# A change to a kernel

A Trainium2 kernel in raw Bass. Each change is traced through the code before it is run; then its result is given, and at the end why.

## The inputs

From the reference program:

~~~python
D_MODEL = 2048
BATCH = 1
SEQ = 512
DEPTH = 1
GRID_W = 64
CTX_LEN = 256
MLA_HEADS = 8
MLA_NOPE = 128
MLA_ROPE = 64
MLA_QK_DIM = MLA_NOPE + MLA_ROPE
MLA_V = 128
MLA_Q_RANK = 512
MLA_KV_RANK = 256
NA_HEADS = 8
NA_HEAD_DIM = 128
NA_KH = 8
NA_KW = 16
MLA_OUT = MLA_HEADS * MLA_V
NA_WIDTH = NA_HEADS * NA_HEAD_DIM
MIX_WIDTH = MLA_OUT + NA_WIDTH
IN_MLA = MLA_Q_RANK + MLA_KV_RANK + MLA_ROPE
IN_WIDTH = IN_MLA + 3 * NA_WIDTH
N_EXPERTS = 16
EC_CAPACITY_FACTOR = 2
D_EXPERT = 1024
ROPE_THETA = 10000.0
EPS = 1e-6
Q_BLOCK = 128
N_MOD = 6
MLA_SCALE = MLA_QK_DIM ** -0.5
NA_SCALE = NA_HEAD_DIM ** -0.5
kernel_name = "hybrid_mla_natten_ec_moe_dit"
_drawn_inputs = setup_inputs
def setup_inputs(seed: int = 0) -> dict:
    key = jax.random.key(seed)
    ks = jax.random.split(key, 32)
    f32 = jnp.float32
    D = D_MODEL
    def nrm(k, shape, scale):
        return jax.random.normal(k, shape, f32) * scale
    def gain(k, shape):
        return 1.0 + 0.02 * jax.random.normal(k, shape, f32)
    return {
        "x": nrm(ks[0], (BATCH, SEQ, D), 1.0),
        "c": nrm(ks[1], (BATCH, D), 1.0),
        "ctx": nrm(ks[2], (BATCH, CTX_LEN, D), 1.0),
        "c_ctx": nrm(ks[3], (D,), 1.0),
        "w_mod": nrm(ks[4], (DEPTH, D, N_MOD * D), 0.5 * D ** -0.5),
        "b_mod": nrm(ks[5], (DEPTH, N_MOD * D), 0.01),
        "g_norm1": gain(ks[6], (DEPTH, D)),
        "w_in": nrm(ks[7], (DEPTH, D, IN_WIDTH), D ** -0.5),
        "g_qa": gain(ks[8], (DEPTH, MLA_Q_RANK)),
        "w_qb": nrm(ks[9], (DEPTH, MLA_Q_RANK, MLA_HEADS * MLA_QK_DIM), MLA_Q_RANK ** -0.5),
        "g_kva": gain(ks[10], (DEPTH, MLA_KV_RANK)),
        "w_kvb": nrm(ks[11], (DEPTH, MLA_KV_RANK, MLA_HEADS * (MLA_NOPE + MLA_V)), MLA_KV_RANK ** -0.5),
        "g_q_mla": gain(ks[12], (DEPTH, MLA_QK_DIM)),
        "g_k_mla": gain(ks[13], (DEPTH, MLA_QK_DIM)),
        "g_q_na": gain(ks[14], (DEPTH, NA_HEAD_DIM)),
        "g_k_na": gain(ks[15], (DEPTH, NA_HEAD_DIM)),
        "rpb_na": nrm(ks[16], (DEPTH, NA_HEADS, 2 * NA_KH - 1, 2 * NA_KW - 1), 0.1),
        "g_out_mla": gain(ks[17], (DEPTH, MLA_OUT)),
        "g_out_na": gain(ks[18], (DEPTH, NA_WIDTH)),
        "w_out": nrm(ks[19], (DEPTH, MIX_WIDTH, D), MIX_WIDTH ** -0.5),
        "g_norm2": gain(ks[20], (DEPTH, D)),
        "w_router": nrm(ks[21], (DEPTH, D, N_EXPERTS), D ** -0.5),
        "w_gate": nrm(ks[22], (DEPTH, N_EXPERTS, D, D_EXPERT), D ** -0.5),
        "w_up": nrm(ks[23], (DEPTH, N_EXPERTS, D, D_EXPERT), D ** -0.5),
        "w_down": nrm(ks[24], (DEPTH, N_EXPERTS, D_EXPERT, D), D_EXPERT ** -0.5),
    }
def setup_inputs(seed=0):
    import zlib
    import numpy as np
    out = dict(_drawn_inputs(seed))
    spreads = {}
    factors = {'b_mod': 3.359,
     'g_norm1': 8.0,
     'g_qa': 8.0,
     'g_kva': 8.0,
     'g_q_mla': 8.0,
     'g_k_mla': 8.0,
     'g_q_na': 8.0,
     'g_k_na': 8.0,
     'rpb_na': 8.0,
     'g_out_mla': 8.0,
     'g_out_na': 8.0,
     'g_norm2': 8.0}
    for name, (base, spread) in spreads.items():
        noise = np.random.default_rng([zlib.crc32(name.encode()), seed]).standard_normal(out[name].shape)
        drawn = base * np.exp(spread * noise) if base else spread * noise
        out[name] = __import__('jax').numpy.asarray(drawn.astype(out[name].dtype))
    for name, factor in factors.items():
        out[name] = (out[name] * factor).astype(out[name].dtype)
    return out
~~~

## The kernel

This version passes the check below. Parts that the changes do not touch are left out, as marked.

~~~python
from contextlib import ExitStack
import numpy as np
import concourse.bass as bass
from concourse import mybir
F32 = mybir.dt.float32
F32R = mybir.dt.float32r
U32 = mybir.dt.uint32
ALU = mybir.AluOpType
ACT = mybir.ActivationFunctionType
AX = mybir.AxisListType
P = 128
D = 2048
KD = D // P
SEQ = 512
CTX = 256
TOK = SEQ + CTX
LT = SEQ // P
# ... lines 18 to 39 left out
MODB = D // NB
# ... lines 41 to 56 left out
HALF = D // 2
assert ROWS == NA_KH and P % ROWS == 0
MOD_RING = 6
MOD_K = KD // (2 * MODB)
# ... lines 61 to 65 left out
UNITS = 2 * LT
# ... lines 67 to 90 left out
BLOCK_AT = [SLOTS.index((W_NA + 4 * b, 0)) for b in range(N_BLOCKS)]
# ... lines 92 to 112 left out
def mod_schedule():
    total = sum(slot_time(s) for s in range(MOD_FIRST, MOD_LAST))
    done, at, plan = 0, 0.0, {}
    for s in range(MOD_FIRST, MOD_LAST):
        at += slot_time(s)
        upto = min(MOD_OPS, -int(-MOD_OPS * at // total))
# ... lines 119 to 128 left out
MOD_GROUP = 4
# ... lines 130 to 144 left out
SPLITS = 4
# ... lines 146 to 149 left out
def attention_plan():
    plan = []
    for h in range(HEADS):
        g = h + 1
        proj_a, proj_b, turns_at = (FIRST_A, FIRST_B, FIRST_TURNS) if h == 0 else (PROJ_A, PROJ_B, TURNS)
        for u in range(UNITS):
# ... lines 156 to 181 left out
            at = n - UNITS * 6 - SPLITS
            if 0 <= at <= SPLITS:
                plan += [("split_lo", 0, at - 1)] * (at > 0) + [("split_hi", 0, at)] * (at < SPLITS)
# ... lines 185 to 191 left out
def first_prep(s):
    at = s - BLOCK_AT[5]
    if at < 0:
        return []
    steps = []
    if at in (2, 3):
        steps.append((("ckv_hi", "ckv_lo")[at - 2], 0, 0))
    if at in (4, 5):
        steps.append((("wkv_hi", "wkv_lo")[at - 4], 0, 0))
    if at % 2 == 0 and at // 2 < PREP:
        steps.append(("proj", 0, at // 2))
    i = (at - 3) // 2
    if at >= 3 and at % 2 == 1 and i < PREP:
# ... lines 205 to 220 left out
class Arena:
    def __init__(self, tensor):
        self.tensor = tensor
    def take(self, at, *dims):
        at = int(at)
        n = int(np.prod(dims))
        flat = self.tensor[:, at:at + n]
        if len(dims) == 1:
            return flat
        names = "abc"[:len(dims)]
        sizes = dict(zip(names[1:], dims[1:]))
        return flat.rearrange(f"p ({' '.join(names)}) -> p {' '.join(names)}", **sizes)
def build_layer(nc, t, out):
    ctx = ExitStack()
    with ctx:
# ... lines 236 to 239 left out
        def sem(name):
            return ctx.enter_context(nc.semaphore(name))
# ... lines 242 to 247 left out
        x1_d = [dram(f"x1_d{i}", (SEQ, HALF)) for i in range(2)]
        K = 256
        arena = Arena(sb("arena", [P, ARENA_KB * K]))
        arena_at = nc.sbuf_base - 4 * ARENA_KB * K
        def own(name, at, *dims, dt=F32R):
            return nc.alloc_sbuf_tensor_at(name, [P, *dims], dt, offset=arena_at + 4 * int(at))[:]
# ... lines 254 to 301 left out
        na_k_hi, na_k_lo = ([own(f"na_k{x}{i}", (64 + 7 * i + at) * K, NA_KEYS + CTX) for i in range(2)] for x, at in (("h", 0), ("l", 3.5)))
        na_q_hi, na_q_lo = ([own(f"na_q{x}{i}", a * K, SEQ) for i, a in enumerate(at)] for x, at in (("h", (78, 90)), ("l", (92, 94))))
# ... lines 304 to 319 left out
        gated = [arena.take((136 + 2 * i) * K, NB) for i in range(2)]
        x1T = [arena.take((140 + 2 * i) * K, 4, P) for i in range(2)]
        junk_d = arena.take(144 * K, NB)
        lgT = arena.take(146 * K, 2, P)
        x1 = arena.take(160 * K, LT, D)
        gate2_b = x1[:, 0, :]
        moe_w = [arena.take(16 * s * K, 4, F_EXP) for s in SLOT_AT]
        moe_wd = [arena.take(16 * s * K, 8, NB) for s in SLOT_AT]
        moe_row = [arena.take(16 * s * K, 2 * D) for s in SLOT_AT]
        moe_two = [arena.take(16 * s * K, 4 * D) for s in SLOT_AT[0:RING:2]]
        acc = [arena.take((16 * SLOT_AT[ACC_SLOTS[i // 2]] + 8 * (i % 2)) * K, D) for i in range(LT)]
        act_on = [arena.take(16 * SLOT_AT[ACC_SLOTS[0]] * K, F_EXP)] + [arena.take(156 * K, F_EXP)] * (PAIRS - 1)
        xsT = arena.take(144 * K, KD, P)
        y_sb = [arena.take((152 + 2 * i) * K, NB) for i in range(2)]
# ... lines 334 to 340 stand in the diff
        lead_mask = arena.take(148 * K, LT, SEQ)
        junk_lead = [arena.take((144 + 2 * i) * K, SEQ) for i in range(2)]
        cst = sb("cst", [P, CONSTS + 2 * KD * 2 + UNITS * HEADS])
        def const(name, *dims):
            at, n = CONST_AT[name]
            flat = cst[:, at:at + n]
            return flat if len(dims) < 2 else flat.rearrange("p (a b) -> p a b", b=dims[1])
        modcol = cst[:, CONSTS:CONSTS + 2 * KD * 2].rearrange("p (k c) -> p k c", c=2)
        o_ss = cst[:, CONSTS + 2 * KD * 2:CONSTS + 2 * KD * 2 + UNITS * HEADS].rearrange("p (a b) -> p a b", b=HEADS)
        actT = cst[:, CONSTS_KEPT:CONSTS_KEPT + KF * P].rearrange("p (k n) -> p k n", n=P)
        ident, sel = const("ident"), const("sel")
        cos2, sin2 = const("cos2", LT, ROPE), const("sin2", LT, ROPE)
        g1, g2, gqa, gkva, gq_b, gkt_b = (const(n) for n in ("g1", "g2", "gqa", "gkva", "gq_b", "gkt_b"))
        gk_nope, gq_nope, gqn, gkn, gout = (const(n) for n in ("gk_nope", "gq_nope", "gqn", "gkn", "gout"))
        bcol, bcol2 = const("bcol"), const("bcol2")
        slot_no, token_no = const("slot_no"), const("token_no", LT, 2)
# ... lines 357 to 369 left out
        member = brow[:].rearrange("p (t s) -> p t s", s=P)
        modrow = sb("modrow", [P, NB])
        w_router = const("cos2", KD, N_EXP)
        w_route = const("sin2", KD, N_EXP)
        st = sb("st", [P, 128])
        rope_t = sb("rope_t", [P, 2, ROPE])
        kpe_eps = sb("kpe_eps", [P, AT])
        lbrow = sb("lbrow", [1, N_EXP])
        lbias = sb("lbias", [P, N_EXP])
        logits = sb("logits", [P, LT, N_EXP])
        probs_r = sb("probs_r", [P, LT, N_EXP])
        picked_t = logits
        slot_t = rope_t[:, 0, :].rearrange("p (a b) -> p a b", b=N_EXP)
# ... lines 383 to 390 stand in the diff
        n_ss, n_ms, n_rs = (st[:, a:a + 8] for a in (26, 34, 42))
        q_ss, q_ms, q_rs = (st[:, a:a + 8] for a in (50, 58, 66))
        k_ss, k_ms, k_rs = (st[:, a:a + 2] for a in (74, 76, 78))
        mx, mx2, nmx = st[:, 80:82], st[:, 82:84], st[:, 84:86]
        lsum, rinv = st[:, 86:90], st[:, 90:94]
        g_ss, g_ms, g_rs = (st[:, a:a + 8] for a in (94, 102, 110))
        e_ss = sb("e_ss", [P, LT, MODB])
        e_sum, e_ms, e_rs, e_inv = (st[:, a:a + 4] for a in (0, 4, 8, 20))
        r_mx, r_nmx, r_sum, r_inv = (st[:, a:a + 2] for a in (12, 14, 16, 18))
        SM = ps("SM", [P, 1024])
        SN = ps("SN", [P, 512])
        TM = ps("TM", [P, 1024])
        TN = ps("TN", [P, 512])
        MJ = ps("MJ", [P, 512])
        TR = ps("TR", [P, 512])
        POOL6 = [SM[:, 0:512], SM[:, 512:1024], SN[:], TM[:, 0:512], TM[:, 512:1024], TN[:]]
        def bank(n):
            return POOL6[n % 6]
        def y_bank(n):
            return (MJ[:], TR[:])[n] if n < 2 else bank(n - 2)
# ... lines 411 to 456 left out
        e_sqd, e_sumd, e_msd, e_rsd = (sem(n) for n in ("e_sqd", "e_sumd", "e_msd", "e_rsd"))
        lg_step, lg_exp, lg_rec, lg_aff, at_full, at_free = (
            sem(n) for n in ("lg_step", "lg_exp", "lg_rec", "lg_aff", "at_full", "at_free"))
        out_done = sem("out_done")
        LEAD_FROM = 2
        RANKED = LEAD_FROM + LT + 2 * LT
        REST_FROM = RANKED + 2
        ALL_FROM = LEAD_FROM + LT + 1
        top_step, x1_scaled = sem("top_step"), sem("x1_scaled")
        member_set, ix_full = sem("member_set"), sem("ix_full")
        moe_in = [sem(f"moe_in{i}") for i in range(PRE - 4)] + load_in
        moe_used, blocks_done = sem("moe_used"), sem("blocks_done")
        gate2_full, gate2_set, sum_gated, pay_set = sem("gate2_full"), sem("gate2_set"), sem("sum_gated"), sem("pay_set")
# ... lines 470 to 477 stand in the diff
            if w >= W_KV and w % 4 == 3:
                eng.wait_ge(acc_full, first_acc(w) + tiles_of(w))
            elif w == 3:
                eng.wait_ge(acc_full, LT)
            else:
                eng.wait_ge(w_used, w - w // 4 + 1)
        def wait_spilled(eng, count):
            for i in range(3):
                eng.wait_ge(spilled[i], 16 * len(range(i, count, 3)))
        def w_part(w, part):
            n = KQ * (Q_RANK if w < W_KV else KV_N if w < W_NA else NB)
            return slice(part * n // 2, (part + 1) * n // 2) if w > W_KV else slice(0, n)
        def w_parts(w):
# ... lines 491 to 496 left out
        def x1_block(nb, tile):
            return x1_d[nb // 2][tile * P:(tile + 1) * P, nb % 2 * NB:nb % 2 * NB + NB]
# ... lines 499 to 512 left out
        LAST_SUM = (SM[:, 0:NB], SM[:, NB:2 * NB], SN[:], TN[:])
        block = ctx.enter_context(nc.Block())
        @block.sync
        def _(sp):
# ... lines 517 to 540 left out
            def load_mod(m):
# ... lines 542 to 544 left out
                if mod_is_row(mb) and kq == 0:
# ... lines 546 to 550 left out
                    sp.dma_start(brow[0:1, :], t["b_mod"][:, bass.ts(2 * MODB + mb, NB)]).then_inc(brow_in, 16)
# ... lines 552 to 619 left out
            for p in range(2, 2 * MODB):
                sp.wait_ge(y_full, LT * (p - 1))
                load_w_out(p)
                if p >= 3 and p % 2:
# ... lines 624 to 627 left out
                    for tile in range(LT):
                        sp.dma_start(x1_block(nb, tile), x1[:, tile, cols]).then_inc(x1_out, 16)
# ... lines 630 to 654 left out
        def _(pe):
# ... lines 656 to 664 left out
            def mod_columns(pos):
# ... lines 666 to 670 left out
                for i in range(4):
                    mm = pe.matmul(MJ[:, 2 * i:2 * i + 2], moda_sum[:, i * P:(i + 1) * P], sel[:, 0:2], start=True, stop=True)
# ... lines 673 to 697 left out
            pe.matmul(TR[:, 0:CTX], ones[:], sqsum[:, SEQ:TOK], start=True, stop=True).then_inc(ss_step, 1)
# ... lines 699 to 701 left out
            for tile in range(AT):
                mm = pe.matmul(MJ[:, 8 + tile:9 + tile], rowsum[0:1, tile * P:(tile + 1) * P], ones[0:1, 0:1], start=True, stop=True)
# ... lines 704 to 706 left out
            for tile in range(AT):
                pe.wait_ge(diag_set, tile + 1)
                dst = RSTD_BANK[:, tile * P:(tile + 1) * P] if tile < LT else TR[:, (tile - LT) * P:(tile - LT + 1) * P]
# ... lines 710 to 726 left out
            def turn(n):
# ... lines 728 to 736 left out
                for i, block_in in enumerate(src):
                    mm = pe.transpose(TR[:, i * P:(i + 1) * P], block_in, ident[:])
                mm.then_inc(tq_full, 1)
            def combine(q):
# ... lines 741 to 743 left out
                for j in range(MOD_GROUP):
                    mm = pe.matmul(MJ[32 * j:32 * j + 32, :], ones[:, 0:32], modacc[(MOD_GROUP * q + j) % len(modacc)], start=True, stop=True)
                mm.then_inc(mc_full, 1)
            def turn_sums(q):
                pe.wait_ge(mc_free, mod_sums_at(q))
                for i in range(4):
                    mm = pe.transpose(MJ[:, i * P:(i + 1) * P], modrow[:, i * P:(i + 1) * P], ident[:])
                mm.then_inc(mc_full, 1)
            def project_prep(g, i):
# ... lines 753 to 760 left out
                if i < LT:
                    for k in range(Q_RANK // P):
                        mm = pe.matmul(MJ[:, 0:QK], cqT[:, k, i * P:(i + 1) * P], wq[g % 2][:, k, :],
                                       start=(k == 0), stop=(k == Q_RANK // P - 1))
                else:
# ... lines 766 to 768 left out
                    for k in range(KV_RANK // P):
                        pe.matmul(MJ[:, 0:NOPE + VD], ckv_hi[:, k, rows], wkv_hi[g % 2][:, k, :], start=(k == 0), stop=False)
                        pe.matmul(MJ[:, 0:NOPE + VD], ckv_hi[:, k, rows], wkv_lo[g % 2][:, k, :], start=False, stop=False)
                        mm = pe.matmul(MJ[:, 0:NOPE + VD], ckv_lo[:, k, rows], wkv_hi[g % 2][:, k, :], start=False, stop=(k == KV_RANK // P - 1))
                mm.then_inc(mj_full, 1)
            def turn_prep(g, i):
# ... lines 775 to 783 left out
                pe.transpose(TR[:, 0:P], m_nrm[:, i % 3, 0:NOPE], ident[:])
                pe.transpose(TR[:, P:2 * P], m_nrm[:, i % 3, NOPE:NOPE + 2 * ROPE], ident[:]).then_inc(tr_full, 1)
# ... lines 786 to 821 left out
            def scores(h, u):
# ... lines 823 to 848 left out
                else:
# ... lines 850 to 855 left out
                    for dst, keys in ((SN[:, 0:WIN], slice(tile * P, tile * P + WIN)), (SN[:, WIN:WIN + CTX], slice(NA_KEYS, NA_KEYS + CTX))):
# ... lines 857 to 863 left out
            def turn_probs(h, u):
# ... lines 865 to 871 left out
                for j in range(chunks):
                    mm = pe.transpose(dst[:, j * P:(j + 1) * P], src[:, j * P:(j + 1) * P], ident[:])
# ... lines 874 to 886 left out
            def turn_out(h, u):
                n = UNITS * h + u
                pe.wait_ge(o_set, n + 1)
                pe.transpose(OT[u % 2], o_sb[:, n % 2, :], ident[:]).then_inc(ot_full, 1)
# ... lines 891 to 927 left out
            def turn_x1(nb, tile):
# ... lines 929 to 934 left out
                for i in range(4):
                    k = 4 * nb + i
                    mm = pe.transpose(TR[:, i * P:(i + 1) * P], x1[:, tile, k * P:(k + 1) * P], ident[:])
                mm.then_inc(xt_full, 1)
            def route(nb, tile):
# ... lines 940 to 943 left out
                for i in range(4):
                    k = 4 * nb + i
                    mm = pe.matmul(MJ[32 * i:32 * i + N_EXP, tile * P:(tile + 1) * P], w_route[:, k, :], x1T[r % 2][:, i, :],
# ... lines 947 to 955 left out
            def keep_clock(n):
                for i in range(n):
                    pe.matmul(TM[:, NB:NB + P], ident[:], ones[:], start=True, stop=True)
            def shift_part():
# ... lines 960 to 962 left out
                for k in range(KD):
                    mm = pe.matmul(MJ[0:1, 128:128 + N_EXP], shift2[:, k:k + 1], w_router[:, k, :], start=(k == 0), stop=(k == KD - 1))
                mm.then_inc(few_full, 1)
            def spread_shift():
                pe.wait_ge(few_set, 1)
                pe.matmul(MJ[:, 160:160 + N_EXP], ones[0:1, :], lbrow[:], start=True, stop=True).then_inc(few_full, 1)
            def turn_aff(tile):
# ... lines 970 to 973 left out
                pe.transpose(AFF[tile % 2][0:N_EXP, 0:P], probs_r[:, tile, 0:N_EXP], ident[:]).then_inc(at_full, 1)
# ... lines 975 to 999 left out
            def spread_lead(tile):
# ... lines 1001 to 1003 left out
                for e in range(2):
                    mm = pe.transpose(LEAD[e][:, tile * P:(tile + 1) * P], lead_p[:, tile, e:e + 1].broadcast_to([P, P]), ident[:])
                mm.then_inc(few_full, 1)
            def count_lead():
                pe.wait_ge(few_set, RANKED + 1)
                flat = lead_t.rearrange("p a b -> p (a b)")
                for i in range(LT):
                    mm = pe.matmul(SN[:, 2 * i:2 * LT], ones[:] if i else tri[:], flat[:, 0:2 * (LT - i)], start=(i == 0), stop=(i == LT - 1))
                mm.then_inc(few_full, 1)
            def turn_picked():
                pe.wait_ge(few_set, REST_FROM + 1)
                for tile in range(LT):
                    mm = pe.transpose(SN[:, tile * N_EXP:(tile + 1) * N_EXP], picked[:, tile * P:(tile + 1) * P], ident[0:N_EXP, 0:N_EXP])
# ... lines 1017 to 1021 left out
                    mm = pe.matmul(TN[:, i * N_EXP:LT * N_EXP], ones[:] if i else tri[:], flat[:, 0:(LT - i) * N_EXP],
                                   start=(i == 0), stop=(i == LT - 1))
                mm.then_inc(few_full, 1)
            join_logits(LT - 1)
            spread_lead(0)
            spread_lead(1)
            turn_aff(LT - 2)
            spread_lead(2)
            keep_clock(5)
            spread_lead(3)
            turn_aff(LT - 1)
            keep_clock(48)
            count_lead()
            keep_clock(4)
# ... lines 1036 to 1059 stand in the diff
                    pe.wait_ge(mt_set, pair)
                pe.wait_ge(xt2_free, 16 * pair + max(4 * (q - 1), 0))
# ... lines 1062 to 1068 stand in the diff
                    mm.then_inc(xt2_full, 1)
                    return
                for i in range(4):
                    k = 4 * q + i
                    for tile in range(LT):
# ... lines 1074 to 1085 stand in the diff
                if pair == 1:
                    pe.wait_ge(member_set, 3)
                for tile in range(LT):
                    mm = pe.matmul(TR[:, 0:N_EXP], member[:, tile, :], probs_r[:, tile, :], start=(tile == 0), stop=(tile == LT - 1))
                mm.then_inc(ix_full, 1)
            def turn_member(pair):
                pe.wait_ge(xt2_free, KD * (pair + 1))
                for tile in range(LT):
                    mm = pe.transpose(MJ[:, tile * P:(tile + 1) * P], member[:, tile, :], ident[:])
                mm.then_inc(mt_full, 1)
            def spread(pair, b, lo, hi):
                if lo == 0:
                    if b == 0:
                        pe.wait_ge(mt_set, pair + 1)
                    pe.wait_ge(y_low, 4 * pair + b + 1)
                for tile in range(lo, hi):
# ... lines 1102 to 1104 left out
                    rows, dst = memberT[:, tile * P:(tile + 1) * P], (SN, TN)[m % 2][:]
# ... lines 1106 to 1121 left out
                mm.then_inc(moe_used, 1)
            def spread_last():
                pe.wait_ge(y_done, 4 * PAIRS)
                for tile in range(LT):
                    if tile >= 2:
                        pe.wait_ge(acc_done, 16 * (PAIRS - 1) + LT * (MODB - 2) + tile + 1)
                    pe.matmul(LAST_SUM[tile], memberT[:, tile * P:(tile + 1) * P].bitcast(F32), y_sb[(MODB - 1) % 2],
                              start=True, stop=True).then_inc(add_full, 1)
            def spread_gate2(j):
                if j == 0:
                    pe.wait_ge(acc_done, 16 * (PAIRS - 1))
                if j >= 2:
                    pe.wait_ge(gate2_set, j - 1)
                row = slice(P // MOD_GROUP * j, P // MOD_GROUP * j + 1)
# ... lines 1136 to 1142 stand in the diff
                    pe.wait_ge(act_done, 2 * pair + q + 1)
                    if pair:
                        pe.wait_ge(at2_free, 2 * pair)
                        pe.wait_ge(acc_done, 16 * pair)
                    for i in range(4):
                        f = 4 * q + i
                        mm = pe.transpose(SN[:, i * P:(i + 1) * P] if q == 0 else TN[:, i * P:(i + 1) * P],
                                          act_on[pair][:, f * P:(f + 1) * P], ident[:])
                    mm.then_inc(at2_full, 1)
            def down(pair, i):
                n = PIECES * pair + KD + i
                if i < 2:
                    pe.wait_ge(at2_free, 2 * pair + i + 1)
                pe.wait_ge(moe_signal(n), moe_count(n))
                w = moe_wd[moe_slot(n)]
                b = i // 2
                for j in range(4):
                    f = 4 * (i % 2) + j
                    for e in range(2):
                        mm = pe.matmul(GU[b][64 * e:64 * e + CAP, :], actT[:, f, 64 * e:64 * e + CAP], w[:, 2 * j + e, :],
                                       start=(f == 0), stop=(f == KF - 1))
                mm.then_inc(moe_used, 1)
            for pair in range(PAIRS):
                more = pair + 1 < PAIRS
                for k in range(KD):
                    if pair == 0 and k == 0:
                        gather_first(0)
                        gather_first(1)
                    pe.wait_ge(xt2_free, KD * pair + k + 1)
# ... lines 1172 to 1185 stand in the diff
                        spread_gate2(k // 2 - 2)
                    if k == (12 if pair else 14):
                        turn_member(pair)
                    if pair == 0 and k == 15:
                        rows_of(0)
                if more:
                    gather(pair + 1, 0)
                turn_act(pair, more)
                if more:
                    gather(pair + 1, 1)
                for i in range(KF):
                    down(pair, i)
                    if more and i == (1 if pair else 0):
                        gather(pair + 1, 2)
# ... lines 1200 to 1207 left out
        def _(sc):
# ... lines 1209 to 1211 left out
            sc.activation(cexp[:], ccol[:], ACT.Exp, scale=-1.0).then_inc(c_step, 1)
# ... lines 1213 to 1218 left out
            def high(w, part=0):
# ... lines 1220 to 1224 left out
                sc.activation(w_hi[w % 2][:, cols], w_raw[w % 3][:, cols], ACT.Copy).then_inc(w_high, 1)
# ... lines 1226 to 1229 left out
            sc.copy(rstd_b[:, SEQ:TOK], TR[:, 0:CTX]).then_inc(rb_copied, 1)
# ... lines 1231 to 1264 left out
            def turned(n):
                sc.wait_ge(tq_full, n + 1)
                if n < LT:
                    for i in range(4):
                        last = sc.activation(cqT[:, i, n * P:(n + 1) * P], TR[:, i * P:(i + 1) * P], ACT.Copy, scale=gqa[:, i:i + 1])
                    last.then_inc(tq_free, 1)
                elif n < Q_ACC:
                    tile = n - LT
                    for i in range(2):
                        last = sc.activation(ckvT[:, i, tile * P:(tile + 1) * P], TR[:, i * P:(i + 1) * P], ACT.Copy, scale=gkva[:, i:i + 1])
                    last.then_inc(tq_free, 1)
                else:
# ... lines 1277 to 1283 left out
                    sc.activation(stage[j % 3], TR[:], ACT.Copy, scale=gain[:, 0:1]).then_inc(tq_free, 1)
# ... lines 1285 to 1287 left out
            def high_latents():
                sc.wait_ge(mod_step, MOD_OPS)
                sc.activation(ckv_hi, ckvT, ACT.Copy).then_inc(kv_high, 1)
            def high_wkv(g):
# ... lines 1292 to 1296 left out
                sc.activation(wkv_hi[g % 2], wkv[g % 2], ACT.Copy).then_inc(kv_high, 1)
            def square_prep(g, i):
                m = PREP * g + i
                sc.wait_ge(mj_full, m + 1)
                if i < LT:
                    sc.copy(m_nrm[:, i % 3, 0:QK], MJ[:, 0:QK]).then_inc(mj_taken, 1)
                else:
                    sc.copy(m_kv[g % 2][:, i - LT, :], MJ[:, 0:NOPE + VD]).then_inc(mj_taken, 1)
# ... lines 1305 to 1339 left out
            def softmax_exp(h, u):
# ... lines 1341 to 1344 left out
                if u % 2 == 0:
                    c = 4 * (h % 2) + tile
                    sc.wait_ge(m_rsd, PREP * h + tile + 1)
                    sc.activation(probs_m.rearrange("p (a b) -> p a b", b=KEYS_2), SM_KEYS, ACT.Exp, bias=nmx[:, 0:1], scale=q_rs[:, c:c + 1],
# ... lines 1349 to 1362 left out
            def take_out(h, u):
# ... lines 1364 to 1369 left out
                sc.activation(o_sb[:, n % 2, :], O[group], ACT.Copy, scale=one).then_inc(o_set, 1)
# ... lines 1371 to 1375 left out
            def high_out(h, u):
# ... lines 1377 to 1379 left out
                sc.activation(mix_hi[k][:, tile * P:(tile + 1) * P], OT[u % 2], ACT.Copy, scale=gout[:, k:k + 1]).then_inc(mix_high, 1)
            def high_w_out(p, c):
# ... lines 1382 to 1386 left out
                sc.activation(wo_hi[p % 2][:, two, :], wo_raw[p % 2][:, two, :], ACT.Copy).then_inc(wo_high, 1)
# ... lines 1388 to 1407 left out
            def take_x1(nb, tile):
# ... lines 1409 to 1412 left out
                sc.copy(x1T[r % 2], TR[:].rearrange("p (a b) -> p a b", b=P)).then_inc(xt_free, 1)
# ... lines 1414 to 1421 left out
            for kind, a, tile in OUT_PLAN:
                if kind == "project" and tile == 1 and 1 <= a < 2 * MODB - 1:
                    for c in range(SPLITS):
                        high_w_out(a + 1, c)
                elif kind == "x1_turn":
                    take_x1(a, tile)
                if (kind, a) == ("route", MODB - 1):
                    sc.wait_ge(x1_add, LT * (2 * MODB - 1) + tile + 1)
                    sc.dma_start(x1_block(MODB - 1, tile), x1[:, tile, D - NB:D]).then_inc(x1_out, 16)
            router_exp(LT - 1)
            sc.wait_ge(x1_out, 16 * LT * MODB)
            sc.wait_ge(e_rsd, 2 * LT)
            for nb in range(MODB):
# ... lines 1435 to 1442 stand in the diff
            for pair in range(PAIRS):
                if pair:
# ... lines 1445 to 1451 stand in the diff
                        sc.copy(gate2_b[:, j * NB:(j + 1) * NB], (SN, TN)[j % 2][:]).then_inc(gate2_set, 1)
                sc.wait_ge(mt_full, pair + 1)
                sc.copy(memberT, MJ[:]).then_inc(mt_set, 1)
                sc.wait_ge(blocks_done, 2 * pair + 1)
                if pair:
                    sc.wait_ge(at2_full, 2 * pair)
                for b in range(2):
                    sc.activation(act_on[pair][:, b * NB:(b + 1) * NB], SM[:, b * NB:(b + 1) * NB], ACT.Silu).then_inc(silu_done, 1)
                for b in range(3):
                    high_rows(pair, b)
        @block.gpsimd
        def _(po):
            po.memset(ones[:], 1.0).then_inc(filled, 1)
# ... lines 1465 to 1567 left out
                    root_prep(g, i)
                elif kind == "na_split":
                    split_na(g, i)
            po.wait_ge(g_rsd, 1)
            po.tensor_scalar(g_ms, g_ss, 1.0 / (HEADS * VD), EPS, ALU.mult, ALU.add).then_inc(g_rsd, 1)
            po.wait_ge(g_rsd, 2)
            root(g_ms, g_rs, g_rsd, 2 * LT)
            for tile in range(LT):
                one = slice(tile, tile + 1)
                po.wait_ge(e_sumd, tile + 1)
                po.tensor_scalar(e_ms[:, one], e_sum[:, one], 1.0 / D, EPS, ALU.mult, ALU.add).then_inc(e_msd, 1)
                po.wait_ge(e_msd, tile + 1)
                root(e_ms[:, one], e_rs[:, one], e_rsd)
                po.wait_ge(e_rsd, 2 * tile + 1)
# ... lines 1582 to 1592 stand in the diff
            ve.tensor_scalar(cexp[:], cexp[:], 1.0, None, ALU.add).then_inc(c_step, 1)
            ve.wait_ge(c_step, 2)
            ve.reciprocal(cexp[:], cexp[:]).then_inc(c_step, 1)
            ve.wait_ge(c_step, 3)
            ve.wait_ge(filled, 4)
            ve.tensor_tensor(csil[:, :, 0:2].rearrange("p k c -> p c k"), ccol[:], cexp[:], ALU.mult).then_inc(c_step, 1)
            for k in range(1, KD):
                ve.wait_ge(x_sq, k + 1)
                if k >= 2:
                    ve.wait_ge(x_add, k - 1)
                ve.tensor_tensor(sqsum, sqsum, sq[k % 2], ALU.add).then_inc(x_add, 1)
            def take_mod(pos):
                ve.wait_ge(ma_used, 4 * pos + 4)
                if pos:
                    ve.wait_ge(ma_col, pos)
                ve.tensor_copy(moda_sum, MODBANK[pos % 2]).then_inc(ma_sum, 1)
            def mod_columns(pos):
                two = slice(MOD_K * pos, MOD_K * pos + MOD_K)
                ve.wait_ge(ma_col, pos + 1)
                ve.tensor_tensor(modcol.rearrange("p (s k) c -> p s k c", s=2)[:, :, two, :],
                                 MJ[:, 0:8].rearrange("p (s k c) -> p s k c", s=2, k=MOD_K),
# ... lines 1614 to 1621 left out
            ve.tensor_copy(rowsum[0:1, SEQ:TOK], TR[0:1, 0:CTX]).then_inc(ss_step, 1)
# ... lines 1623 to 1625 left out
            ve.tensor_scalar(x_ms, MJ[:, 8:8 + AT], 1.0 / D, EPS, ALU.mult, ALU.add).then_inc(ss_step, 1)
            ve.wait_ge(ss_step, 5)
            for tile in range(AT):
                if tile >= 2:
                    ve.wait_ge(rb_full, tile - 1)
                ve.tensor_scalar(diag[tile % 2], ident, x_rstd[:, tile:tile + 1], None, ALU.mult).then_inc(diag_set, 1)
# ... lines 1632 to 1641 left out
            for pos in range(2 * MODB):
                two = slice(MOD_K * pos, MOD_K * pos + MOD_K)
                scale = slice(KD + MOD_K * pos, KD + MOD_K * pos + MOD_K)
# ... lines 1645 to 1647 left out
                ve.scalar_tensor_tensor(mul1[:, two, :], modcol[:, scale, :], 1.0, g1[:, two].unsqueeze(2).broadcast_to([P, MOD_K, 2]),
# ... lines 1649 to 1702 left out
            def take_sums(q):
# ... lines 1704 to 1706 left out
                ve.tensor_copy(modrow[:], MJ[:]).then_inc(mc_free, 1)
            def take_turned_sums(q):
                ve.wait_ge(mc_full, mod_sums_at(q) + 1)
                at = MOD_GROUP * (MOD_GROUP * q - MODB)
                blocks = slice(at, at + 4 * MOD_GROUP)
                ve.tensor_tensor(modcol2[:, blocks].rearrange("p (j i) -> p j i", i=4),
                                 MJ[:].rearrange("p (i j r) -> p j i r", j=MOD_GROUP, r=P // MOD_GROUP)[:, :, :, 0],
# ... lines 1714 to 1728 left out
            def turned_prep(g, i):
# ... lines 1730 to 1732 left out
                if i < LT:
                    cols = slice(i * P, (i + 1) * P)
                    if g == 0:
                        ve.tensor_copy(m_qT[a][:, cols], TR[:, 0:P])
                        ve.tensor_copy(m_q2T[a][:, cols], TR[:, P:2 * P]).then_inc(tr_free, 1)
                        return
                    ve.tensor_copy(q_hi[a][:, cols], TR[:, 0:P]).then_inc(nope_high, 1)
                    ve.tensor_copy(m_q2T[a][:, cols], TR[:, P:2 * P])
                    ve.wait_ge(nope_high, m + 1)
                    ve.tensor_tensor(q_lo[g][:, cols], TR[:, 0:P], q_hi[a][:, cols].bitcast(F32), ALU.subtract).then_inc(tr_free, 1)
                else:
                    cols = slice((i - LT) * P, (i - LT + 1) * P)
                    c, at = divmod((i - LT) * P, KEYS_2)
                    half = slice(c * ROPE, (c + 1) * ROPE)
                    if g == 0:
                        ve.tensor_scalar(m_kT[a][:, cols], TR[:, 0:P], gk_nope[:, 0:1], None, ALU.mult)
                        ve.tensor_copy(m_k2T[a][half, at:at + P], TR[half, P:2 * P]).then_inc(tr_free, 1)
                        return
                    ve.tensor_scalar(k_hi[a][:, cols], TR[:, 0:P], gk_nope[:, 0:1], None, ALU.mult).then_inc(nope_high, 1)
                    ve.tensor_copy(m_k2T[a][half, at:at + P], TR[half, P:2 * P])
                    ve.wait_ge(nope_high, m + 1)
                    ve.scalar_tensor_tensor(k_lo[g][c][:, at:at + P], TR[:, 0:P], gk_nope[:, 0:1], k_hi[a][:, cols].bitcast(F32),
# ... lines 1755 to 1790 left out
            def row_max(h, u):
# ... lines 1792 to 1801 left out
                else:
# ... lines 1803 to 1805 left out
                    ve.tensor_tensor_reduce(biased[:, 0:WIN], SN[:, 0:WIN], bias_w[h % 2][:, tile, :], 1.0, NEG,
                                            ALU.add, ALU.max, mx[:, 1:2]).then_inc(mx_part, 1)
                    ve.tensor_scalar(biased[:, WIN:WIN + CTX], SN[:, WIN:WIN + CTX], 1.0, None, ALU.mult, ALU.max,
# ... lines 1809 to 1872 left out
            def take_logits(tile):
# ... lines 1874 to 1876 left out
                ve.tensor_copy(lgT[:, tile % 2, :], MJ[:, tile * P:(tile + 1) * P]).then_inc(lg_take, 1)
# ... lines 1878 to 1911 left out
            for kind, a, tile in OUT_PLAN:
                if kind == ("project" if a < 2 * MODB - 1 else "project_end"):
                    residual(a, tile)
                    if (a, tile) == (1, 0):
                        ve.wait_ge(few_full, 1)
                        ve.tensor_copy(lbrow[:], MJ[0:1, 128:128 + N_EXP]).then_inc(few_set, 1)
                    if (a, tile) == (1, 1):
                        ve.wait_ge(few_full, 2)
                        ve.tensor_copy(lbias[:], MJ[:, 160:160 + N_EXP]).then_inc(few_set, 1)
# ... lines 1921 to 1956 left out
            ve.tensor_tensor(lead_slot, SN[:, 0:2 * LT].rearrange("p (a b) -> p a b", b=2), lead_t, ALU.mult).then_inc(few_set, 1)
# ... lines 1958 to 1972 left out
            def take_picked():
                ve.wait_ge(few_full, ALL_FROM + 1)
                ve.tensor_copy(picked_t[:], SN[:, 0:LT * N_EXP].rearrange("p (a b) -> p a b", b=N_EXP)).then_inc(few_set, 1)
# ... lines 1976 to 1981 left out
            def members(pair):
                if pair:
                    ve.wait_ge(ix_full, pair)
                    ve.wait_ge(mt_full, pair)
                ve.tensor_tensor(member.rearrange("p t (e s) -> p t e s", s=CAP),
                                 slot_no.unsqueeze(1).unsqueeze(1).broadcast_to([P, LT, 2, CAP]),
                                 (slot_t[:, :, 2 * pair:2 * pair + 2] if pair else lead_slot).unsqueeze(3).broadcast_to([P, LT, 2, CAP]),
                                 ALU.is_equal).then_inc(member_set, 1)
            def add_scales():
                ve.wait_ge(e_rsd, 2 * LT)
                ve.tensor_copy(token_no[:, :, 1], e_rs).then_inc(idx_set, 1)
            def members_ahead():
                ve.tensor_tensor(member_1.rearrange("p t (e s) -> p t e s", s=CAP),
# ... lines 1995 to 2004 stand in the diff
                                 ALU.mult, ALU.add).then_inc(xt2_free, 1)
            def take_xsT(pair, q):
                ve.wait_ge(xt2_full, KD + 4 * (pair - 1) + q + 1)
                src = (TR, MJ)[q % 2]
                for i in range(4):
                    k = 4 * q + i
                    ve.tensor_scalar(xsT[:, k, :], src[:, i * P:(i + 1) * P], mul2[:, k:k + 1], shift2[:, k:k + 1],
                                     ALU.mult, ALU.add).then_inc(xt2_free, 1)
            def take_rows(pair):
                ve.wait_ge(ix_full, pair + 1)
                for e in range(2):
                    rows = slice(64 * e, 64 * e + CAP)
                    ve.tensor_copy(g_now[rows, pair % 2:pair % 2 + 1], TR[rows, 2 * pair + e:2 * pair + e + 1]).then_inc(pay_set, 1)
# ... lines 2018 to 2028 left out
            def accumulate(pair, b, lo, hi):
                cols = slice(b * NB, (b + 1) * NB)
                for tile in range(lo, hi):
                    m = 16 * pair + LT * b + tile
                    src, dst = (SN, TN)[m % 2][:], acc[tile][:, cols]
# ... lines 2034 to 2041 left out
            def gate_sum(j):
                cols = slice(j * NB, (j + 1) * NB)
                if j == 0:
                    ve.wait_ge(x1_scaled, LT * MODB)
                    ve.wait_ge(e_rsd, 2 * LT)
                ve.wait_ge(gate2_full, j + 1)
                for tile in range(LT):
                    dst, done = acc[tile][:, cols], 2 * (LT * j + tile)
                    ve.wait_ge(acc_done, 16 * (PAIRS - 2) + LT * j + tile + 1)
                    ve.tensor_tensor(dst, dst, (SN, TN)[j % 2][:], ALU.mult).then_inc(sum_gated, 1)
                    ve.wait_ge(sum_gated, done + 1)
                    ve.scalar_tensor_tensor(dst, x1[:, tile, cols], e_inv[:, tile:tile + 1], dst, ALU.mult, ALU.add).then_inc(sum_gated, 1)
            members(0)
            take_first(0)
            take_first(1)
# ... lines 2057 to 2063 stand in the diff
                top_eight(2 * k - 4)
                top_eight(2 * k - 3)
            pick()
            take_first(6)
            take_first(7)
            take_picked()
            take_first(8)
# ... lines 2071 to 2077 stand in the diff
            for pair in range(PAIRS):
                more = pair + 1 < PAIRS
                if pair:
                    accumulate(pair - 1, 3, 0, LT)
                if not more:
                    for j in range(MODB):
                        gate_sum(j)
                if more:
                    members(pair + 1)
                for b in range(2):
                    ve.wait_ge(silu_done, 2 * pair + b + 1)
                    if b == 0:
                        ve.wait_ge(blocks_done, 2 * pair + 2)
                    else:
# ... lines 2092 to 2094 left out
                for q in range(2):
                    ve.wait_ge(at2_full, 2 * pair + q + 1)
                    ve.tensor_copy(actT[:, 4 * q:4 * q + 4, :], (SN, TN)[q][:].rearrange("p (a b) -> p a b", b=P)).then_inc(at2_free, 1)
# ... lines 2098 to 2126 left out
CONST_SIZES = (("ident", P), ("slot_no", CAP), ("token_no", 2 * LT), ("cos2", LT * ROPE), ("sin2", LT * ROPE), ("sel", N_EXP), ("g1", KD), ("g2", KD), ("gqa", Q_RANK // P),
# ... lines 2128 to 2131 left out
CONST_AT = {}
# ... lines 2133 to 2135 left out
def shape_constants():
# ... lines 2137 to 2140 left out
    ang = np.concatenate([row[:, None] * inv, col[:, None] * inv], axis=-1).astype(np.float32)
# ... lines 2142 to 2144 left out
    return {
        "ident": np.eye(P, dtype=np.float32),
        "cos2": by_tile(np.concatenate([cos, cos], axis=-1)),
        "sin2": by_tile(np.concatenate([-sin, sin], axis=-1)),
        "token_no": np.repeat(np.arange(SEQ, dtype=np.float32).reshape(LT, P).T, 2, axis=1),
# ... lines 2150 to 2170 left out
def laid_out(inputs):
# ... lines 2172 to 2175 left out
    tokens = np.concatenate([x, np.asarray(inputs["ctx"])[0]], axis=0)
    consts = shape_constants() | {
# ... lines 2178 to 2180 left out
        "gout": np.concatenate([columns(g["g_out_mla"]), columns(g["g_out_na"])], axis=1),
# ... lines 2182 to 2189 left out
    gate_up = np.concatenate([gate, up], axis=1).transpose(0, 2, 3, 1, 4).reshape(PAIRS, KD, P, 2 * D)
    down = g["w_down"].reshape(PAIRS, 2, 2, 4, P, MODB, NB).transpose(0, 5, 2, 4, 3, 1, 6).reshape(PAIRS, KF, P, 2 * D)
    pieces = np.concatenate([gate_up, down], axis=1).reshape(PAIRS * PIECES, P, 2 * D)
    return {
# ... lines 2194 to 2198 left out
        "c_col": np.concatenate([columns(np.asarray(inputs["c"])[0]), columns(inputs["c_ctx"])], axis=1),
        "consts": np.concatenate([consts[n].astype(np.float32) for n, _ in CONST_SIZES], axis=1),
# ... lines 2201 to 2205 left out
        "w_qkv": np.concatenate([qb, kvb], axis=2),
# ... lines 2207 to 2223 left out
~~~

## The check

Each version is built for the chip and then run in the instruction-level simulator with its race detector on. The run must end, and the outputs must be finite and agree with the reference within bounds. A version can fail by a data race, a semaphore race, a deadlock, NaN or inf, wrong values, a read of memory that it has not written, or a refusal by the build. The simulator fills memory that was never written with NaN and refuses most reads of bytes that still belong to an earlier tile.

## Change 1, to the kernel above

~~~diff
--- before.py
+++ after.py
@@ -334,7 +334,6 @@
         y_lo = [own(f"y_lo{i}", (152 + 2 * i) * K, NB) for i in range(2)]
         y_hi = [own(f"y_hi{i}", (156 + 2 * i) * K, NB) for i in range(2)]
         member_1 = arena.take(152 * K, LT, P)
-        rows_0 = arena.take(148 * K, HALF)
         rows_1 = arena.take(152 * K, D)
         picked = arena.take(156 * K, SEQ)[0:N_EXP]
         tri = arena.take(159 * K, P)
@@ -383,8 +382,8 @@
         lead_p, lead_rank, lead_t, lead_slot = (st[:, a:a + 2 * LT].rearrange("p (a b) -> p a b", b=2) for a in (30, 38, 46, 54))
         topv = arena.take(158 * K, CAP)[0:N_EXP]
         g_now = st[:, 26:28]
-        rows_idx = [st[:, a:a + 1].bitcast(U32) for a in (28, 24)]
-        rows_rs = [st[:, a:a + 1] for a in (29, 25)]
+        rows_idx = st[:, 24:25].bitcast(U32)
+        rows_rs = st[:, 25:26]
         x_ms, x_rstd = st[:, 0:AT], st[:, 6:6 + AT]
         qa_ss, qa_ms, qa_rstd = (st[:, a:a + 2] for a in (12, 14, 16))
         b_ss, b_ms, b_rstd = st[:, 18:22], st[:, 22:24], st[:, 24:26]
@@ -470,8 +469,8 @@
         xt2_full, xt2_free = sem("xt2_full"), sem("xt2_free")
         silu_done, act_done, at2_full, at2_free, y_done = (
             sem(n) for n in ("silu_done", "act_done", "at2_full", "at2_free", "y_done"))
-        idx_full, idx_set, x1_out, rows_0_in, rows_1_in, rows_set = (
-            sem(n) for n in ("idx_full", "idx_set", "x1_out", "rows_0_in", "rows_1_in", "rows_set"))
+        idx_full, idx_set, x1_out, rows_1_in, rows_set = (
+            sem(n) for n in ("idx_full", "idx_set", "x1_out", "rows_1_in", "rows_set"))
         y_high, y_low, mt_full, mt_set, add_full, acc_done = (
             sem(n) for n in ("y_high", "y_low", "mt_full", "mt_set", "add_full", "acc_done"))
         def wait_used(eng, w):
@@ -1036,24 +1035,16 @@
             def gather_first(k):
                 if k == 0:
                     pe.wait_ge(member_set, 1)
-                if k in (0, 4):
+                if k % 4 == 0:
                     pe.wait_ge(x1_scaled, LT * (k // 4 + 1))
                 if k >= 2:
                     pe.wait_ge(xt2_free, k - 1)
-                if k >= KD // 2:
-                    if k == KD // 2:
-                        pe.wait_ge(rows_set, 1)
-                    at = (k - KD // 2) * P
-                    pe.transpose((TR, MJ)[k % 2][:, 0:P], rows_0[:, at:at + P], ident[:]).then_inc(xt2_full, 1)
-                    return
                 for tile in range(LT):
                     mm = pe.matmul((TR, MJ)[k % 2][:, 0:P], x1[:, tile, k * P:(k + 1) * P], member[:, tile, :],
                                    start=(tile == 0), stop=(tile == LT - 1))
                 mm.then_inc(xt2_full, 1)
             def gather(pair, q):
                 if q == 0:
-                    if pair == 2:
-                        pe.wait_ge(x1_scaled, LT * MODB)
                     pe.wait_ge(member_set, pair + 2)
                     pe.wait_ge(pay_set, 2 * pair)
                 if q == 1:
@@ -1062,7 +1053,7 @@
                 dst = (TR, MJ)[q % 2]
                 if pair == 1:
                     if q == 0:
-                        pe.wait_ge(rows_set, 2)
+                        pe.wait_ge(rows_set, 1)
                     for i in range(4):
                         k = 4 * q + i
                         mm = pe.transpose(dst[:, i * P:(i + 1) * P], rows_1[:, k * P:(k + 1) * P], ident[:])
@@ -1074,12 +1065,11 @@
                         mm = pe.matmul(dst[:, i * P:(i + 1) * P], x1[:, tile, k * P:(k + 1) * P], member[:, tile, :],
                                        start=(tile == 0), stop=(tile == LT - 1))
                 mm.then_inc(xt2_full, 1)
-            def find_rows(pair):
-                if pair:
-                    pe.wait_ge(member_set, 2)
-                pe.wait_ge(idx_set, pair + 1)
+            def find_rows():
+                pe.wait_ge(member_set, 2)
+                pe.wait_ge(idx_set, 1)
                 for tile in range(LT):
-                    mm = pe.matmul(SN[:, 0:2], (member, member_1)[pair][:, tile, :], token_no[:, tile, :], start=(tile == 0), stop=(tile == LT - 1))
+                    mm = pe.matmul(SN[:, 0:2], member_1[:, tile, :], token_no[:, tile, :], start=(tile == 0), stop=(tile == LT - 1))
                 mm.then_inc(idx_full, 1)
             def rows_of(pair):
                 pe.wait_ge(xt2_free, KD * (pair + 1))
@@ -1136,7 +1126,7 @@
                 pe.matmul((SN, TN)[j % 2][:], ones[row, :], modrow[row, :], start=True, stop=True).then_inc(gate2_full, 1)
             def turn_act(pair, more):
                 if pair == 0:
-                    pe.wait_ge(idx_set, 3)
+                    pe.wait_ge(idx_set, 2)
                 if not more:
                     pe.wait_ge(gate2_set, MODB)
                 for q in range(2):
@@ -1172,14 +1162,12 @@
                     gate_up(pair, k)
                     if pair == 0 and k + 2 < KD:
                         gather_first(k + 2)
-                    if pair == 0 and k == 0:
-                        find_rows(0)
                     if pair == 0 and k == 5:
                         turn_picked()
                     if pair == 0 and k == 6:
                         count_picked()
                     if pair == 0 and k == 7:
-                        find_rows(1)
+                        find_rows()
                     if pair and k in (1, 2):
                         spread(pair - 1, 3, 2 * k - 2, 2 * k)
                     if not more and k in (4, 6, 8, 10):
@@ -1435,8 +1423,6 @@
                 cols = slice(nb * NB, (nb + 1) * NB)
                 for tile in range(LT):
                     sc.activation(x1[:, tile, cols], x1[:, tile, cols], ACT.Copy, scale=e_rs[:, tile:tile + 1]).then_inc(x1_scaled, 1)
-            sc.wait_ge(rows_0_in, 16)
-            sc.activation(rows_0, rows_0, ACT.Copy, scale=rows_rs[0]).then_inc(rows_set, 1)
             def high_rows(pair, b):
                 sc.wait_ge(y_done, 4 * pair + b + 1)
                 sc.copy(y_hi[b % 2], y_sb[b % 2]).then_inc(y_high, 1)
@@ -1445,7 +1431,7 @@
                     high_rows(pair - 1, 3)
                 if pair == 0:
                     sc.wait_ge(rows_1_in, 32)
-                    sc.activation(rows_1, rows_1, ACT.Copy, scale=rows_rs[1]).then_inc(rows_set, 1)
+                    sc.activation(rows_1, rows_1, ACT.Copy, scale=rows_rs).then_inc(rows_set, 1)
                 if pair == PAIRS - 1:
                     for j in range(MODB):
                         sc.wait_ge(sum_gated, 2 * LT * (j + 1))
@@ -1582,11 +1568,9 @@
                 po.tensor_tensor(e_inv[:, one], e_ms[:, one], e_rs[:, one], ALU.mult).then_inc(e_rsd, 1)
             po.wait_ge(idx_set, 2)
             po.wait_ge(x1_out, 16 * LT * MODB)
-            po.indirect_dma_start(rows_0, None, x1_d[1], bass.IndirectOffsetOnAxis(ap=rows_idx[0], axis=0)).then_inc(rows_0_in, 16)
-            po.wait_ge(idx_set, 3)
             for i in range(2):
                 po.indirect_dma_start(rows_1[:, i * HALF:(i + 1) * HALF], None, x1_d[i],
-                                      bass.IndirectOffsetOnAxis(ap=rows_idx[1], axis=0)).then_inc(rows_1_in, 16)
+                                      bass.IndirectOffsetOnAxis(ap=rows_idx, axis=0)).then_inc(rows_1_in, 16)
         @block.vector
         def _(ve):
             ve.wait_ge(c_step, 1)
@@ -1995,10 +1979,10 @@
                                  slot_no.unsqueeze(1).unsqueeze(1).broadcast_to([P, LT, 2, CAP]),
                                  slot_t[:, :, 2:4].unsqueeze(3).broadcast_to([P, LT, 2, CAP]),
                                  ALU.is_equal).then_inc(member_set, 1)
-            def take_index(pair):
-                ve.wait_ge(idx_full, pair + 1)
-                ve.tensor_copy(rows_rs[pair], SN[:, 1:2])
-                ve.tensor_copy(rows_idx[pair], SN[:, 0:1]).then_inc(idx_set, 1)
+            def take_index():
+                ve.wait_ge(idx_full, 1)
+                ve.tensor_copy(rows_rs, SN[:, 1:2])
+                ve.tensor_copy(rows_idx, SN[:, 0:1]).then_inc(idx_set, 1)
             def take_first(k):
                 ve.wait_ge(xt2_full, k + 1)
                 ve.tensor_scalar(xsT[:, k, :], (TR, MJ)[k % 2][:, 0:P], mul2[:, k:k + 1], shift2[:, k:k + 1],
@@ -2057,7 +2041,6 @@
             add_scales()
             top_eight(0)
             take_first(2)
-            take_index(0)
             top_eight(1)
             for k in range(3, 6):
                 take_first(k)
@@ -2071,7 +2054,7 @@
             take_slots()
             members_ahead()
             take_first(9)
-            take_index(1)
+            take_index()
             for k in range(10, KD):
                 take_first(k)
             take_rows(0)
~~~

### Trace

1. The hunks in order.
   - `rows_0` (arena 148K, HALF = 1024 elements) is dropped.
   - `rows_idx`/`rows_rs` become single APs at st columns 24 and 25.
   - Semaphore `rows_0_in` is dropped.
   - `gather_first`: the transpose branch for k >= 8 is gone, and the x1_scaled wait comes at every k % 4 == 0.
   - `gather`: the pair 2 wait on x1_scaled is gone, and the rows_set wait goes from 2 to 1.
   - `find_rows` has no argument and always uses `member_1`, bank SN.
   - `turn_act` waits idx_set 2 instead of 3.
   - In the PE loop, `find_rows(0)` at k = 0 is gone.
   - ScalarE: the rows_0 wait and scaling are gone; rows_1 uses `rows_rs`.
   - GpSimd: the rows_0 gather and `wait_ge(idx_set, 3)` are gone.
   - VectorE: `take_index` has no argument, and its first call is gone.

2. Names and st columns. The old lists were `(28, 24)` and `(29, 25)`, and index 1 served rows_1. The new `st[:, 24:25]` and `st[:, 25:26]` are those same columns. `g_now` is 26:28, `e_inv` 20:24 and `lead_p` begins at 30, so nothing new overlaps. Each is a [P, 1] AP, legal as an indirect offset and as an ACTIVATE scale. Every printed use of the removed names is in the diff; omitted lines are not judged.

3. The count of idx_set. Its printed increments are `add_scales` (1) and the one `take_index` (2). `find_rows` waits 1 and needs `token_no[:, :, 1]`, which `add_scales` writes: matched. GpSimd waits 2 and needs `rows_idx`, whose writing instruction carries `.then_inc(idx_set, 1)`: matched. `turn_act` waits 2, needing SN read out by `take_index`: matched. All increments come from the one VectorE queue, a strict FIFO, so value 2 cannot be reached without `take_index`.

4. idx_full and rows_set. `find_rows` raises idx_full once, and `take_index` waits 1. rows_set now has the single increment after rows_1's scaling, and `gather(1, 0)` waits 1. Neither has a second producer in print.

5. Could gather_first read unscaled x1? Column k lies in block nb = k // 4, since NB = 512 holds four groups of 128. ScalarE scales four tiles per nb, so nb is complete at 4·(nb+1).
   - k = 0 waits 4 and k = 4 waits 8.
   - k = 8 waits 12 and k = 12 waits 16.
   - k = 9 to 11 follow k = 8 on PE and use the same block.
   `pe.wait_ge(x1_scaled, LT * (k // 4 + 1))` therefore covers all sixteen columns.

6. The pair 2 wait that was removed. Gathering for pair 2 reads all of x1 scaled. PE passed x1_scaled 16 at `gather_first(12)`, much earlier in the same instruction stream, so the removed wait is redundant.

7. Do the values agree? The old path fetched unscaled rows from x1_d[1], scaled by the gathered e_rs, and transposed. The new path multiplies scaled x1 columns by one-hot `member`. Each yields xsT[:, k, :] with features on partitions and 128 slots on columns. Two experts with 64 slots fill the width. k = 0 to 7 already take this form, with the same dtypes, so columns 8 to 15 get the same rounding.

8. Banks for k >= 8. `(TR, MJ)[k % 2][:, 0:P]` is used as before, and `pe.wait_ge(xt2_free, k - 1)` keeps k behind `take_first(k - 2)`, the last reader of that bank. For k = 8 the wait is 7, meaning take_first(6) has ended. For k = 15 it is 14. The group opens with start at tile 0 and closes at tile 3, clearing the written bits of a bank with no other live group.

9. `member` is now read through k = 15; could it be overwritten meanwhile? `members(1)` waits `ix_full` 1 and `mt_full` 1. PE issues `turn_member(0)` at k = 14, and `rows_of(0)` at k = 15, both after gather_first(15), which is issued at k = 13. The Trainium skill's TensorE page states that matmuls start and complete in program order, so either increment implies the gathers have finished.

10. Memory at 148K to 152K. xsT covers 144K to 152K, so xsT[:, 8, :] starts at 148K, where rows_0 stood. The rows_0 gather no longer writes there, and `take_first(8)` is the first writer of that part of xsT. Does that write hit live `lead_mask` (148K to 156K)? The lead mask feeds the ranks, which feed lead_slot and then `members(0)`, and member_set 1 precedes even the first gather. The exact mask reads are in omitted lines, but the data chain runs through them before take_first(0).

11. rows_1 at 152K to 160K overlaps member_1, picked, topv and tri. Removing `find_rows(0)` does not move its fill: GpSimd waits idx_set 2, set by `take_index`, after idx_full. On PE, turn_picked (k = 5), count_picked (k = 6) and find_rows (k = 7) all precede idx_full. So PE's reads of picked, tri and member_1 have ended. VectorE's topv work precedes take_index on its queue.

12. SN without the first find_rows. count_lead writes SN[:, 0:8]; VectorE reads it into lead_slot. The next writer is `turn_picked`, after `few_set` REST_FROM + 1 = 17, raised behind that read. Then `take_picked` reads SN. `find_rows` writes it after `member_set` 2, from `members_ahead`, which VectorE issues after `take_picked`. SN is then free until turn_act, guarded in step 3.

13. Waits lost with the removed blocks. PE lost the idx_set wait at k = 0 and rows_set 1 at k = 8. The latter stood for rows_0 data, now unused, and for x1_scaled 16, replaced by step 5. ScalarE lost rows_0_in, but its next wait in pair 0 is `rows_1_in` 32, which implies idx_set 2 and x1_out through GpSimd. DMA completion is counted in 16s and two DMAs make 32, so the full total means both landed.

14. Could a cycle form? At k = 6 PE needs x1_scaled 12, and ScalarE raises it after x1_out and e_rsd only, with nothing waiting on pair 0's PE work. At k = 7 PE issues gather_first(9), then find_rows, needing member_set 2; VectorE does members_ahead before take_first(9), then take_index. At k = 8 PE needs xt2_free 9, from take_first(8), already past. VectorE then goes on with k = 10 to 15. At k = 14 turn_member needs xt2_free 16, available since gather_first(15) went out at k = 13. ScalarE's rows_1_in follows take_index and needs nothing later from PE. No cycle.

15. Ranking: no fault was followed to a failure. The riskiest new access is PE reading x1 columns 8 to 15 in place of rows_0, closed by the x1_scaled wait at k = 8 and 12; next are the added gather reads of `member`, closed by ix_full and mt_full. The residue is omitted lines that might still count on the old semaphore totals. The forecast is a pass.

Verdict before the run: it passes the check (chance of passing: 92 in 100).

### Result

The version passed the check. It also gave the right result on a Trainium2 chip.

## Why change 1 passed

A near version deadlocked:

~~~text
DeadlockException: Deadlock detected!
simulate(): machine quiescent with 22 timeline(s) still parked — deadlock:
  core 0 I-12198: parked on SemWait { wait: SyncWait { sync_type: semaphore, id: 243, ant_name: Some("y_done"), wait_mode: sem_ge_imm, wait_value: Some(1), wait_reg: None }, receive_overhead_ns: 8 }
  core 0 I-16180: parked on SemWait { wait: SyncWait { sync_type: semaphore, id: 241, ant_name: Some("at2_full"), wait_mode: sem_ge_imm, wait_value: Some(1), wait_reg: None }, receive_overhead_ns: 7 }
[cut]
~~~

From that version to this one:

~~~diff
--- before.py
+++ after.py
@@ -1127,5 +1127,5 @@
             def turn_act(pair, more):
                 if pair == 0:
-                    pe.wait_ge(idx_set, 3)
+                    pe.wait_ge(idx_set, 2)
                 if not more:
                     pe.wait_ge(gate2_set, MODB)
~~~

The easiest place to break was the count of `idx_set`. The change deletes one of its increments: the two calls `take_index(0)` and `take_index(1)` become one `take_index()`. The printed increments are now one in `add_scales` and one in `take_index`, so the semaphore ends at 2. Every wait on the old total had to drop with it, and `pe.wait_ge(idx_set, 2)` in `turn_act` does so. It still means that `take_index` has read `SN` before `turn_act` overwrites that bank.

The near version keeps `pe.wait_ge(idx_set, 3)`, which nothing can meet. PE would stop before the transposes that raise `at2_full`. The message shows an instruction parked on `at2_full` at 1, which fits VectorE's `2 * pair + q + 1` for pair 0. Another is parked on `y_done` at 1, which fits `high_rows(0, 0)`. The list is cut and does not show the wait on `idx_set`, so PE's own park is likely rather than shown; the one-line difference leaves no other cause.

The rule is that a wait above the sum of all increments never ends. It comes from the code's counts, and the Trainium skill's hang page lists unsatisfiable semaphore waits among the usual causes.

The trace in hindsight. The forecast was right. Step 3 decided it: it counted two increments of `idx_set` and matched all three waits, `turn_act`'s included, which is exactly the line the near version got wrong.

Recounted: `x1_scaled` 12 at k = 8 and 16 at k = 12, `few_set` 17, and the 148K start of `xsT[:, 8, :]` all hold.

Steps 2, 10 and 12 rested partly on left-out lines: unseen uses of removed names, the reads of `lead_mask`, and the `few_set` increments. The pass settles in the simulator that no left-out line relied on an old semaphore total in a way that stalls or races. The chip run gave the right result too.

To carry over. When a change removes one of several increments of a shared semaphore, recount the remaining increments and check every wait on it, on all engines: none may exceed the new total, and each must still cover the event it guarded.
